# A change to a kernel

A Trainium2 kernel in raw Bass. Each change is traced through the code before it is run; then its result is given, and at the end why.

## The inputs

From the reference program:

~~~python
D_MODEL = 1024
BATCH = 1
SEQ = 256
DEPTH = 2
GRID_W = 64
CTX_LEN = 256
EPS = 1e-6
A_WIDTH = 512
A_CONV = 3
B_HEADS = 4
B_DK = 128
B_DV = 128
B_CONV = 3
B_CHUNK = 64
B_QK = B_HEADS * B_DK
B_VW = B_HEADS * B_DV
IN_EVEN = 3 * A_WIDTH + 2 * B_QK + 2 * B_VW + 4 * B_HEADS
MIX_EVEN = A_WIDTH + B_VW
C_HEADS = 8
C_Q_LORA = 384
C_KV_LORA = 256
C_NOPE = 128
C_ROPE = 64
C_VDIM = 128
C_QBLOCK = 128
IN_ODD = C_Q_LORA + C_KV_LORA + C_ROPE
MIX_ODD = C_HEADS * C_VDIM
ROPE_BASE = 10000.0
P_HEADS = 8
P_NKEYS = 128
P_NEXP = P_NKEYS * P_NKEYS
P_DKEY = 128
P_TOPK = 16
P_BLOCK = 128
N_EVEN = (DEPTH + 1) // 2
N_ODD = DEPTH // 2
kernel_name = 'hybrid_conv_deltanet_mla_peer_dit'
~~~

The reference program's inputs, by name, type and shape:

~~~text
x: float32 [1, 256, 1024]
c: float32 [1, 1024]
ctx: float32 [1, 256, 1024]
c_ctx: float32 [1024]
w_mod: float32 [2, 1024, 6144]
b_mod: float32 [2, 6144]
norm1: float32 [2, 1024]
norm2: float32 [2, 1024]
ev_w_in: float32 [1, 1024, 3600]
ev_a_conv: float32 [1, 3, 512]
ev_qkv_conv: float32 [1, 3, 1536]
ev_a_log: float32 [1, 2, 4]
ev_dt_bias: float32 [1, 2, 4]
ev_o_norm: float32 [1, 128]
ev_w_out: float32 [1, 1024, 1024]
od_w_in: float32 [1, 1024, 704]
od_q_norm: float32 [1, 384]
od_kv_norm: float32 [1, 256]
od_w_uq: float32 [1, 384, 1536]
od_w_ukv: float32 [1, 256, 2048]
od_w_out: float32 [1, 1024, 1024]
p_w_q: float32 [2, 1024, 1024]
p_keys: float32 [2, 8, 2, 128, 64]
p_u: float32 [2, 16384, 1024]
p_v: float32 [2, 16384, 1024]
norm_f: float32 [1024]
~~~

## The kernel

This version passes the check below. Parts that the changes do not touch are left out, as marked.

~~~python
from contextlib import ExitStack
import numpy as np
import concourse.bass as bass
from concourse import mybir
F32 = mybir.dt.float32
U32 = mybir.dt.uint32
ALU = mybir.AluOpType
ACT = mybir.ActivationFunctionType
AX = mybir.AxisListType.X
P = 128
D = 1024
KT = D // P
# ... lines 13 to 20 left out
PH = 8
# ... lines 22 to 32 left out
NBANK = 8
NBANK_FIRST = 6
NBANK_SUMS = 4
# ... lines 36 to 89 left out
def qkv_groups(s, g):
    if s:
        yield from blank(2)
        g.extend(("ht", "m0", t, h) for t in (2 * s, 2 * s + 1) for h in range(2))
# ... lines 94 to 118 left out
def mixer_groups(s, g):
    tiles = (2 * s, 2 * s + 1)
# ... lines 121 to 139 left out
    if s == 0:
        g += [("ht", "p0", 0, h) for h in range(2)] + [("q0a",), ("s0", 0, 0)]
        g += [("ht", "p0", 1, h) for h in range(2)] + [("q0b",), ("q0", 0, 2)]
# ... lines 143 to 145 left out
    else:
        g += [("ht", "p0", t, h) for t in tiles for h in range(2)]
# ... lines 148 to 162 left out
def early_groups(g):
    g.append(("mcol",))
    for t in EARLY_TILES:
        g += [("ht", "m1", t, h) for h in range(2)] + [("lkv", t)] + ([("lq", t)] if t >= 2 else [])
# ... lines 167 to 177 left out
def attention_groups(g):
    g += [("ht", "m1", 3, h) for h in range(2)] + [("lkv", 3), ("lq", 3), ("ckvT", 3)]
# ... lines 180 to 182 left out
    for u in range(HC, UNITS + 3):
# ... lines 184 to 186 left out
        if u == TURN_STEP:
            g += [("ht", "p1", 2, h) for h in range(2)]
        g += [(n, v) for n, v in (("pT", u - 2), ("oT", u - 3)) if HC <= v < UNITS]
def late_groups(g):
    pair = lambda t, j: [("q1", t, j)] + [("s1", t, j, p) for p in range(2)]
    g += [("out1", 3, 0)] + pair(2, 1) + [("out1", 3, 1)] + pair(2, 2) + pair(2, 3)
    g += [("ht", "p1", 3, h) for h in range(2)]
    for j in range(4):
        g += pair(3, j)
def group_names():
    first = [("ht", "m0", t, h) for t in (0, 1) for h in range(2)]
# ... lines 198 to 231 left out
def build(nc, T, out):
    with ExitStack() as ctx:
# ... lines 234 to 264 left out
        ps = ctx.enter_context(nc.psum_tensor("ps", [P, 8, 512], F32))
# ... lines 266 to 322 left out
        S = area(27648, 2, 512)
# ... lines 324 to 405 left out
        GROUPS = group_names()
        N_FIRST = GROUPS.index(("ht", "m0", 2, 0))
        product = Order(sem("product_done"), GROUPS)
        bank_free = [sem(f"bank_free{b}") for b in range(NBANK)]
        w_landed = [sem(f"w_landed{i}") for i in range(4)]
        w_ab_landed = sem("w_ab_landed")
        half_landed = [sem(f"half_landed{i}") for i in range(4)]
        x_landed = sem("x_landed")
        consts_landed = sem("consts_landed")
        c_landed = sem("c_landed")
        row_landed = [sem(f"mod_bias_landed{i}") for i in range(4)]
        mod_done = sem("mod_chunk_done")
        mod_taken = sem("mod_chunk_taken")
        rows_stored = [sem(f"mod_rows_stored{i}") for i in range(2)]
        bc_names = [("g0", 0), ("g0", 1), ("p0", 0), ("p0", 1), ("keys0", 0), ("keys0", 1),
                    ("m1",), ("lat",), ("g1",), ("p1",), ("keys1",), ("pg0",), ("pg1",), ("nf",)]
        bc_landed = {n: sem("landed_" + "_".join(map(str, n))) for n in bc_names}
        act_steps = sem("act_steps")
        dve_steps = sem("dve_steps")
        norm_events = ([(n, t) for s in range(2) for n in ("m0", "p0") for t in (2 * s, 2 * s + 1)]
                       + [("m1", t) for t in range(NTOK)] + [("p1", t) for t in (2, 3)]
                       + [("f", t) for t in (2, 3)])
        ssq_ready = Order(sem("ssq_ready"), norm_events)
        h_ready = Order(sem("h_ready"), norm_events)
        silu_c = sem("silu_c_ready")
        rows_ready = sem("mod_rows_ready")
        rows_zero = sem("mod_rows_zeroed")
        sums_zero = sem("mod_sums_zeroed")
        column_done = sem("mod_column_turned")
        column_taken = sem("mod_column_taken")
        xa_conv = Order(sem("xa_scaled"), [(s, b) for s in range(2) for b in range(4)])
        conv_ready = Order(sem("conv_ready"), [(s, j) for s in range(2) for j in range(6)])
        centre_ready = Order(sem("centre_tap_ready"), [(s, j) for s in range(2) for j in range(6)])
        gate_taken = Order(sem("gate_block_copied"), [(s, b) for s in range(2) for b in range(4)])
        eps_ready = sem("eps_ready")
        silu_ready = Order(sem("qkv_silu_ready"), [(s, j) for s in range(2) for j in range(6)])
        square_ready = Order(sem("qk_square_ready"), [(s, j) for s in range(2) for j in range(4)])
        qk_ready = sem("qk_normed")
        ya_ready = sem("y_a_ready")
        sp_act = sem("softplus_act")
        sp_dve = sem("softplus_dve")
        pq = [(q, d) for q in range(4) for d in range(2)]
        by_chunk = [(k, k + 2) for k in range(2)]
        lg_ready = [Order(sem(f"lg_ready{k}"), [(q, d) for q in by_chunk[k] for d in range(2)]) for k in range(2)]
        a_ready = [Order(sem(f"a_ready{k}"), by_chunk[k]) for k in range(2)]
        intra_ready = [Order(sem(f"intra_ready{k}"), [(q, d) for q in by_chunk[k] for d in range(2)]) for k in range(2)]
        xy_ready = [Order(sem(f"xy_ready{k}"), [(n, q, lv) for q in by_chunk[k]
                                                for lv in BLOCK_LEVELS for n in "XY"])
                    for k in range(2)]
        bm_ready = [Order(sem(f"level_ready{k}"), [(q, lv) for q in by_chunk[k] for lv in BLOCK_LEVELS[1:]])
                    for k in range(2)]
        xzero_ready = [Order(sem(f"inverse_zeros_ready{k}"), by_chunk[k]) for k in range(2)]
        kd_ready = Order(sem("kd_ready"), pq)
        r_ready = Order(sem("r_ready"), pq)
        s_ready = Order(sem("state_ready"), ["zero"] + pq)
        osq_ready = Order(sem("o_square_ready"), list(range(NTOK)))
        yb_ready = Order(sem("y_b_ready"), list(range(NTOK)))
        x_ready = Order(sem("x_ready"), [("m0", t) for t in range(NTOK)] + [("p0", t) for t in range(NTOK)]
                        + [("m1", t) for t in (2, 3)] + [("p1", t) for t in (2, 3)])
        LATENTS = [("lkv", 0), ("lkv", 1), ("lkv", 2), ("lq", 2), ("lkv", 3), ("lq", 3)]
        lsq_ready = Order(sem("latent_square_ready"), LATENTS)
        lat_ready = Order(sem("latent_ready"), LATENTS)
        late_names = ["kv1", "ukv", "q_1", "uq_n", "uq_r", "uq_n3", "uq_r3", "ukv_3", "out1_0", "out1_1", "q1_0", "q1_1", "q1_2"]
        late_landed = {n: sem(f"w_{n}_landed") for n in late_names}
        qr_ready = Order(sem("q_rope_ready"), [2, 3])
        nmax_ready = Order(sem("row_max_ready"), list(range(2 * HC)))
        pexp_ready = Order(sem("exp_ready"), list(range(2 * HC)))
        prob_ready = Order(sem("prob_ready"), list(range(HC, 2 * HC)))
        merged_max = sem("merged_max_ready")
        alpha_ready = sem("old_share_ready")
        stored = sem("stored")
        slot_landed = [sem(f"slot_landed{k}") for k in range(RING)]
        slot_free = sem("slot_free")
        dots_ready = sem("dots_ready")
        coef_ready = sem("coef_ready")
        diag_ready = sem("diag_ready")
        ranked = sem("head_ranked")
        gmax_ready = sem("gate_max_ready")
        gexp_ready = sem("gate_exp_ready")
# ... lines 485 to 490 stand in the diff
        for i, name in enumerate(GROUPS):
            if name in FIXED_BANK:
# ... lines 493 to 498 stand in the diff
                bank = (i - (N_FIRST if i < N_ATTENTION else N_LATE)) % NBANK_SUMS
# ... lines 500 to 505 stand in the diff
            bank, before = place_of[name]
            if before:
                pe.wait_ge(bank_free[bank], before)
            return ps[:, bank, :]
        def in_bank(eng, name):
            eng.wait_ge(product.sem, product.count(name))
            return ps[:, bank_of(name), :]
        def free_bank(ins, name):
            ins.then_inc(bank_free[bank_of(name)], 1)
# ... lines 515 to 522 stand in the diff
        load_at, slot_uses, last_use = {}, [0] * 4, [None] * 4
        for name, last, slot in LOADS:
            slot_uses[slot] += 1
            load_at[name] = (slot, slot_uses[slot], last_use[slot])
            last_use[slot] = last
        def weight_slot(slot):
            return area(20480, 4096) if slot == 3 else wring[:, slot * 4096:(slot + 1) * 4096]
        def weights(eng, name):
            slot, use, _ = load_at[name]
            eng.wait_ge(w_landed[slot], 16 * use)
            return weight_slot(slot)
        def load_weight(sp, name, src):
            slot, _, before = load_at[name]
            if before is not None and before[0] == "mod":
                sp.wait_ge(mod_done, MODS.index(before[1:]) + 1)
            elif before is not None:
                sp.wait_ge(product.sem, product.count(before))
            k, n = src.shape[1], src.shape[2]
            dst = weight_slot(slot)[:, 0:k * n].rearrange("p (k n) -> p k n", k=k)
            sp.dma_start(dst, src).then_inc(w_landed[slot], 16)
        half_at = [name for name, _ in HALF_LOADS]
        def half_slot(i):
            return wring[:, (i % 4) * 2048:(i % 4 + 1) * 2048]
        def load_half(sp, i):
            c, half = half_at[i]
            if i >= 4:
                sp.wait_ge(product.sem, product.count(HALF_LOADS[i - 4][1]))
            else:
                sp.wait_ge(product.sem, product.count((("out0", 1, 1), ("q0", 0, 3))[i // 2]))
            if c == 6:
                src = T["ev_w_in"][512 * half:512 * half + 512, 3072:3584].rearrange("(k p) n -> p k n", p=P)
                dst = half_slot(i).rearrange("p (k n) -> p k n", k=4)
            else:
                src = ktiles(T["ev_w_in"], 512 * c + 256 * half, 512 * c + 256 * half + 256)
                dst = half_slot(i).rearrange("p (k n) -> p k n", k=KT)
            sp.dma_start(dst, src).then_inc(half_landed[i % 4], 16)
        def half_weights(eng, c, half):
            i = half_at.index((c, half))
            eng.wait_ge(half_landed[i % 4], 16 * (i // 4 + 1))
            return half_slot(i)
        def w_in_block(eng, s, c, b):
            if s == 0:
                w = weights(eng, ("w_in", c)).rearrange("p (k n) -> p k n", k=KT)
                return w[:, :, b * P:(b + 1) * P]
            w = half_weights(eng, c, b // 2).rearrange("p (k n) -> p k n", k=KT)
            return w[:, :, (b % 2) * P:(b % 2 + 1) * P]
        def ktiles(w, lo, hi):
            return w.rearrange("(k p) n -> p k n", p=P)[:, :, lo:hi]
        def heads(ap):
            return ap.rearrange("p (h c) -> p h c", h=HB)
        def over_heads(matrix):
            return matrix.unsqueeze(1).broadcast_to((P, HB, P))
        def over_blocks(bank):
            return bank.rearrange("p (u c) -> p u c", c=HALF)
        def by_dir(mat):
            return mat.rearrange("p (d h) c -> p d h c", d=2)
        def over_units(masks):
            return masks.unsqueeze(2).broadcast_to((P, 2, HB, HALF))
        def level_masks(lv):
            return block_mask(1 + 2 * BLOCK_LEVELS.index(lv), 2)
        block_ident = block_mask(0, 1)
        turned_masks = block_mask(NMASK - 2, 2)
        def corner(full, i, j):
            return full.rearrange("p d (h c) -> p (d h) c", h=HB)[rows_of(i), :, rows_of(j)]
        def xf_free(eng, q):
            if q % 2:
                for d in range(2):
                    for n in ("KK", "QK"):
                        taken(eng, (n, q, d))
            else:
                eng.wait_ge(product.sem, product.count(("D", q + 1, 1)))
        def per_head(col):
            return col.unsqueeze(2).broadcast_to((P, HB, P))
        def tok(t):
            return slice(t * P, (t + 1) * P)
        def unit(q, d):
            s, k = q // 2, q % 2
            return 2 * s + (k if d == 0 else 1 - k)
        INCL = (GE, LE)
        SUM_TO = (LE, GE)
# ... lines 603 to 619 left out
        def norm_pe(pe, stage, t, src):
            pe.wait_ge(h_ready.sem, h_ready.count((stage, t)))
            for half in range(2):
                name = ("ht", stage, t, half)
# ... lines 624 to 628 left out
        def norm_take(eng, copy, stage, t, half, slot, dst=None):
            bank = in_bank(eng, ("ht", stage, t, half))
            free_bank(copy((hT if dst is None else dst)[:, 4 * half:4 * half + 4, tok(slot)], bank.rearrange("p (k t) -> p k t", k=4)),
                      ("ht", stage, t, half))
# ... lines 633 to 637 left out
        def modulated_act(act, s, t):
            act.wait_ge(column_taken, N_COLUMNS)
            bank = in_bank(act, ("ht", "m0", t, 0))
# ... lines 641 to 643 left out
            free_bank(last, ("ht", "m0", t, 0))
        def modulated_dve(dve, s, t):
            dve.wait_ge(column_taken, N_COLUMNS)
            bank = in_bank(dve, ("ht", "m0", t, 1))
# ... lines 648 to 652 left out
            free_bank(last, ("ht", "m0", t, 1))
# ... lines 654 to 783 left out
        def mixer_dve(dve, s):
# ... lines 785 to 798 left out
            def chunk(q):
# ... lines 800 to 806 left out
                elif s:
# ... lines 808 to 982 left out
        def mixer_pe(pe, s):
# ... lines 984 to 1021 left out
            def first_scores():
                w = [weights(pe, ("w_out0", s, c)).rearrange("p (k n) -> p k n", k=KT) for c in range(2)]
                pe.wait_ge(ya_ready, 2)
                banks = {}
                for t in tiles:
                    for c in range(2):
                        banks[t, c] = out_bank(pe, ("out0", t, c))
                        accumulate(banks[t, c], [(m["ya"][:, k, tok(t)], w[c][:, k, :]) for k in range(4)], True, False)
# ... lines 1030 to 1032 left out
                for t in tiles:
                    taken(pe, ("ybT", t))
                    for c in range(2):
                        product.mark(accumulate(banks[t, c], [(m["yb"][:, k, tok(t)], w[c][:, 4 + k, :])
                                                              for k in range(4)], False, True), ("out0", t, c))
                w = weights(pe, ("w_q0", s, 0)).rearrange("p (k n) -> p k n", k=KT)
                for t, name in ((0, ("q0a",)), (1, ("q0b",))):
                    norm_pe(pe, "p0", t, m["hx2"][:, t, :])
                    for half in range(2):
                        taken(pe, ("ht", "p0", t, half))
# ... lines 1043 to 1177 left out
            for t in tiles:
                for half in range(2):
                    taken(pe, ("ht", "p0", t, half))
# ... lines 1181 to 1195 left out
        def qkv_pe(pe, s):
# ... lines 1197 to 1205 left out
            for t in tiles:
                for half in range(2):
                    taken(pe, ("ht", "m0", t, half))
# ... lines 1209 to 1481 left out
        def mod_dve(dve, n):
            V = nc.vector
            dve.wait_ge(row_landed[n % 4], 32 * sum(1 + is_gain(m) for m in range(n % 4, n + 1, 4)))
# ... lines 1485 to 1508 left out
        def first_block(block):
# ... lines 1510 to 1516 left out
                for n in range(N_COLUMNS):
                    load_mod(n)
                sp.dma_start(w_ab, ktiles(T["ev_w_in"], 3584, 3600)).then_inc(w_ab_landed, 16)
                sp.wait_ge(x_landed, 16)
                sp.dma_start(x[:, 2:4, :], T["x"].rearrange("(t p) d -> p t d", p=P)).then_inc(x_landed, 16)
                for c in W_IN_ORDER:
                    load_weight(sp, ("w_in", c), ktiles(T["ev_w_in"], c * 512, (c + 1) * 512))
                for n in range(N_COLUMNS, len(MODS)):
                    load_mod(n)
                mixer_dma(sp, 0)
            @block.gpsimd
            def _(pool):
                nc.gpsimd.memset(eps_col, EPS).then_inc(eps_ready, 1)
                nc.gpsimd.memset(straight[:, 0:4 * P], 0.0).then_inc(rows_zero, 1)
                nc.gpsimd.memset(diag[:, 0:4, :], 0.0).then_inc(rows_zero, 1)
                pool.dma_start(consts[:, :], T["consts"]).then_inc(consts_landed, 16)
                pool.wait_ge(rows_zero, 2)
                for n in range(4):
                    load_mod_rows(pool, n)
                pool.dma_start(iota16[:, :], T["iota16"]).then_inc(consts_landed, 16)
                pool.dma_start(conv_w[:, :, :], T["conv_w"]).then_inc(consts_landed, 16)
                pool.dma_start(alog, T["a_log"].partition_broadcast(P)).then_inc(consts_landed, 16)
                pool.dma_start(dtb, T["dt_bias"].partition_broadcast(P)).then_inc(consts_landed, 16)
                pool.dma_start(ogain, T["o_norm"].partition_broadcast(P)).then_inc(consts_landed, 16)
                for n in range(len(MODS)):
                    pool.wait_ge(rows_ready, n + 1)
                    store_mod_rows(pool, n)
                    if n:
                        wait_stored(pool, n - 1) if n > 1 else pool.wait_ge(rows_stored[0], 32)
                    if n and n + 3 < len(MODS):
                        if n <= N_COLUMNS:
                            pool.wait_ge(column_done, n)
                        load_mod_rows(pool, n + 3)
                wait_stored(pool, len(MODS) - 1)
            @block.scalar
            def _(act):
                act.wait_ge(c_landed, 16)
                nc.scalar.activation(sT, sTin, ACT.Silu).then_inc(silu_c, 1)
                act.wait_ge(eps_ready, 1)
                for t in range(2):
                    norm_act(act, "m0", t, hbuf0[0][:, t, :], (x_landed, 16))
                for t in range(2):
                    modulated_act(act, 0, t)
                act.wait_ge(consts_landed, 6 * 16)
                whole(qkv_act(act, 0))
                beside(mixer_act(act, 0), rest_act(act, 0))
            @block.vector
            def _(dve):
                nc.vector.memset(ps[:, 6:8, 0:P], 0.0).then_inc(sums_zero, 1)
                for t in range(2):
                    norm_scale_dve(dve, t, hbuf0[0][:, t, :])
                for n in range(N_COLUMNS):
                    mod_dve(dve, n)
                    column_dve(dve, n)
                for t in range(2):
                    modulated_dve(dve, 0, t)
                dve.wait_ge(consts_landed, 6 * 16)
                whole(qkv_dve(dve, 0))
                dve.sem_inc(slot_free, RING)
                dve_step(nc.vector.memset(S[:, :, :], 0.0))
                dve.sem_inc(s_ready.sem, 1)
                s_ready.done += 1
                beside(mixer_dve(dve, 0), rest_dve(dve, 0), lambda n: mod_dve(dve, n))
            @block.tensor
            def _(pe):
                pe.wait_ge(silu_c, 1)
                pe.wait_ge(sums_zero, 1)
                mod_pe(pe, 0)
                pe.wait_ge(consts_landed, 6 * 16)
                for t in range(2):
                    norm_pe(pe, "m0", t, hbuf0[0][:, t, :])
                for n in range(1, N_COLUMNS):
                    keep_busy(5, 4)
                    mod_pe(pe, n)
                    column_pe(pe, n - 1)
                keep_busy(5, 4)
                column_pe(pe, N_COLUMNS - 1)
                keep_busy(5, 4)
                whole(qkv_pe(pe, 0))
# ... lines 1596 to 1602 stand in the diff
        VALUES_SLOT = 6144 // (2 * D)
        def sums_pool(pool, G, par, k, table):
            pool.wait_ge(slot_free, G * TOPK + k + 1)
            if G == 0 and k == KEYS_SLOT:
                pool.wait_ge(product.sem, product.count(("s0", 1, 3)))
            if G == 4 * PH and k == VALUES_SLOT:
                pool.wait_ge(product.sem, product.count(("oT", UNITS - 1)))
            nc.gpsimd.indirect_dma_start(
                ring[:, k % RING, :], None, table,
                bass.IndirectOffsetOnAxis(ap=expert_cur[:, par, k:k + 1], axis=0),
            ).then_inc(slot_landed[k % RING], 16)
        def sums_of_heads_pool(pool, heads, table):
            for G in heads:
                pool.wait_ge(ranked, G + 1)
                for k in range(TOPK):
                    sums_pool(pool, G, G % 2, k, table)
        def sums_act(act, G, par, j):
            g = slice(j * GRP, (j + 1) * GRP)
            act.wait_ge(dots_ready, G * GROUPS_OF_HEAD + j + 1)
            act_step(nc.scalar.activation(acts[:, par, g], dots[:, par, g], ACT.Gelu))
            act_step(*[nc.scalar.activation(coef[:, par, k:k + 1], acts[:, par, k:k + 1], ACT.Copy,
                                            scale=gate_cur[:, par, k:k + 1])
                       for k in range(j * GRP, (j + 1) * GRP)])
            for k in range(j * GRP, (j + 1) * GRP):
                nc.scalar.activation(diag[:, k % RING, :], const(IDENT), ACT.Copy,
                                     scale=coef[:, par, k:k + 1]).then_inc(diag_ready, 1)
        def gate_exp_act(act, G):
            act.wait_ge(gmax_ready, G + 1)
            nc.scalar.activation(gate_exp[:, :], best[:, :], ACT.Exp, bias=gate_stat[:, 0:1],
                                 accum_out=gate_stat[:, 1:2]).then_inc(gexp_ready, 1)
        def head_act(act, G, par, rank_next, between=lambda: None):
            act.wait_ge(ranked, G + 1)
            for j in range(GROUPS_OF_HEAD):
                if j in STAGE_AT:
                    between()
                sums_act(act, G, par, j)
                if j == 1 and rank_next:
                    gate_exp_act(act, G + 1)
        def tile_summed(eng, T_):
            eng.wait_ge(slot_free, (T_ + 1) * SLOTS + RING)
        def tile_sum_act(act, T_, place):
            tile_summed(act, T_)
            for i in range(2):
                nc.scalar.copy(place.rearrange("p (a b) -> p a b", a=2)[rows_of(i)], sum_of(T_, i, 1 - i)).then_inc(
                    peer_crossed, 1)
        def tile_sum_dve(dve, T_, place):
            tile_summed(dve, T_)
            for i in range(2):
                nc.vector.tensor_copy(straight.rearrange("p (a b) -> p a b", a=2)[rows_of(i)], sum_of(T_, i, i)).then_inc(
                    peer_straight, 1)
            dve.wait_ge(peer_straight, 2 * T_ + 2)
            dve.wait_ge(peer_crossed, 2 * T_ + 2)
            dve_step(nc.vector.tensor_tensor(place, place, straight[:, :], ALU.add))
        def tile_open_pe(pe, T_):
            if T_ == 0:
                sum_banks_taken(pe, uses_first)
                pe.wait_ge(mod_taken, len(MODS))
            elif T_ == 5:
                for name in GROUPS[-NBANK_SUMS:]:
# ... lines 1662 to 1667 stand in the diff
            pe.wait_ge(peer_crossed, 2 * T_ + 2)
            pe.wait_ge(peer_straight, 2 * T_ + 2)
        def head_pe(pe, G, between=lambda: None):
            for j in range(GROUPS_OF_HEAD):
                if j in STAGE_AT:
                    between()
                opens = j == 0 and G % PH == 0
                if opens:
                    tile_open_pe(pe, G // PH)
                pe.wait_ge(diag_ready, G * TOPK + GRP * j + GRP)
                for c in range(2):
                    for i in range(2):
                        for s in range(GRP):
                            slot, o = (GRP * j + s) % RING, (i + s) % 2
                            last = nc.tensor.matmul(ps[rows_of(o), sum_bank(G // PH, i, c), :],
                                                    diag[rows_of(i), slot, rows_of(i)],
                                                    ring[rows_of(i), slot, D + 512 * c:D + 512 * c + 512],
                                                    start=opens, stop=True, skip_group_check=True)
                last.then_inc(slot_free, GRP)
        def scores_of(G):
            if G >= 4 * PH:
                return score1[G // PH - 2][:, G % PH, :]
            return area(16384 + G * 256, 256)
        def rank_dve(G, par):
            V, step = nc.vector, dve_step
            both = [(p, scores_of(G)[:, p * NKEY:(p + 1) * NKEY], score_left[:, p * NKEY:(p + 1) * NKEY])
                    for p in range(2)]
            square = cand[:, :].rearrange("p (a b) -> p a b", a=TOPK)
            across = (P, 2, TOPK, TOPK)
            step(*[V.max(top_val[:, p, 0:8], cur) for p, cur, _ in both])
            yield
            step(*[V.max_index(top_idx[:, p, 0:8], top_val[:, p, 0:8], cur) for p, cur, _ in both],
                 *[V.match_replace(left, top_val[:, p, 0:8], cur, -3e38) for p, cur, left in both])
            yield
            step(*[V.max(top_val[:, p, 8:16], left) for p, _, left in both])
            yield
            step(*[V.max_index(top_idx[:, p, 8:16], top_val[:, p, 8:16], left) for p, _, left in both],
                 V.tensor_tensor(square, top_val[:, 0, :].unsqueeze(2).broadcast_to((P, TOPK, TOPK)),
                                 top_val[:, 1, :].unsqueeze(1).broadcast_to((P, TOPK, TOPK)), ALU.add))
            yield
            step(V.max(best[:, 0:8], cand[:, :]))
            yield
            step(V.max_index(best_pos[:, 0:8], best[:, 0:8], cand[:, :]),
                 V.match_replace(cand_left[:, :], best[:, 0:8], cand[:, :], -3e38),
                 V.tensor_scalar(gate_stat[:, 0:1], best[:, 0:1], -1.0, None, ALU.mult))
            yield
            step(V.max(best[:, 8:16], cand_left[:, :]))
            dve_step.eng.sem_inc(gmax_ready, 1)
            yield
            step(V.max_index(best_pos[:, 8:16], best[:, 8:16], cand_left[:, :]))
            yield
            step(V.tensor_scalar(pos_ab[:, 0, :], best_pos[:, :], 4, None, ALU.logical_shift_right),
                 V.tensor_scalar(pos_ab[:, 1, :], best_pos[:, :], 15, None, ALU.bitwise_and))
            yield
            step(V.tensor_tensor(onehot[:, :, :, :], iota16[:, :].unsqueeze(1).unsqueeze(1).broadcast_to(across),
                                 pos_ab[:, :, :].unsqueeze(3).broadcast_to(across), ALU.is_equal))
            yield
            step(V.tensor_tensor(onehot[:, :, :, :], onehot[:, :, :, :],
                                 top_idx[:, :, :].unsqueeze(2).broadcast_to(across), ALU.mult))
            yield
            step(V.tensor_reduce(sel_ab[:, :, :], onehot[:, :, :, :], AX, ALU.add))
            yield
            dve_step.eng.wait_ge(gexp_ready, G + 1)
            step(V.scalar_tensor_tensor(out=expert_cur[:, par, :], in0=sel_ab[:, 0, :],
                                        scalar=float(NKEY), in1=sel_ab[:, 1, :], op0=ALU.mult, op1=ALU.add),
                 V.reciprocal(gate_stat[:, 2:3], gate_stat[:, 1:2]))
            yield
            step(V.tensor_scalar(gate_cur[:, par, :], gate_exp[:, :], gate_stat[:, 2:3], None, ALU.mult))
            dve_step.eng.sem_inc(ranked, 1)
            yield
        RANK_FROM = 9
        RANK_EARLY = TOPK - RANK_FROM
        RANK_STEPS = 14
        STAGE_AT = range(TOPK // GRP)
        SUM_AT = 3
        RANKS = [rank_dve(G, G % 2) for G in range(6 * PH)]
        def rank_steps(rank, first, last):
            for _ in range(first, last):
                next(rank)
        def head_dve(dve, G, place, rank_next, rank_after, between=lambda starts: None, sum_before=lambda: None):
# ... lines 1748 to 1764 left out
        def heads_dve(dve, heads, between=lambda starts: None, at_head=lambda G: None):
            first, last = heads[0] // PH, heads[-1] // PH
            ranks = {G: RANKS[G] for G in heads}
            for G in heads:
                T_ = G // PH
                at_head(G)
                head_dve(dve, G, tile_place(T_), ranks.get(G + 1), ranks.get(G + 2), between,
                         (lambda: tile_sum_dve(dve, T_ - 1, tile_place(T_ - 1))) if T_ > first and G % PH == 0
                         else (lambda: None))
            tile_sum_dve(dve, last, tile_place(last))
        def tile_place(T_):
            return hx2[:, T_, :] if T_ < NTOK else hx2_1[T_ - 2]
# ... lines 1777 to 1798 left out
        def by_part(stages):
# ... lines 1800 to 1802 left out
            def between(starts):
# ... lines 1804 to 1807 left out
                elif opened[0]:
# ... lines 1809 to 1811 left out
        def weave_at(G):
            return sum(G >= first for first in EARLY_AT)
# ... lines 1814 to 1818 left out
        def turned_act(act, t):
            taken(act, ("mcol",))
            bank = in_bank(act, ("ht", "m1", t, 0))
# ... lines 1822 to 1825 left out
            free_bank(last, ("ht", "m1", t, 0))
        def turned_dve(dve, t):
            taken(dve, ("mcol",))
            bank = in_bank(dve, ("ht", "m1", t, 1))
# ... lines 1830 to 1834 left out
            free_bank(last, ("ht", "m1", t, 1))
        def latent_pe(pe, name, t):
            taken(pe, ("ht", "m1", t, 0))
# ... lines 1838 to 1842 left out
            yield
            taken(pe, ("ht", "m1", t, 1))
            product.mark(accumulate(bank[:, 0:n], pairs[4:8], False, True), (name, t))
        LATENT_PLACE = {"lkv": (QL, KVL, 0), "lq": (0, QL, 1)}
        def latent_act(act, name, t):
            lo, n, i = LATENT_PLACE[name]
            bank = in_bank(act, (name, t))
            col = slice(2 * t + i, 2 * t + i + 1)
            act_step(nc.scalar.activation(lat[t][:, lo:lo + n], bank[:, 0:n], ACT.Square, accum_out=lssq[:, col]))
            if name == "lkv":
                for at in range(QL + KVL, QL + KVL + (2 if t < 2 else 1) * ROPE, ROPE):
                    act_step(nc.scalar.copy(lat[t][:, at:at + ROPE], bank[:, KVL:KVL + ROPE]))
            lsq_ready.mark(nc.scalar.activation(lrst[:, col], lssq[:, col], ACT.Sqrt, bias=eps_col, scale=1.0 / n),
                           (name, t))
        def rope(dve, dst, src, t, nh, tmp, last_read=None):
            V = nc.vector
            s4, d4 = (v.rearrange("p (h a b n) -> p h a b n", h=nh, a=2, b=2) for v in (src, dst))
            cs = [rope_cs[:, t - 2, i].unsqueeze(1).broadcast_to((P, nh, 2, 16)) for i in range(2)]
            tmps = [tmp[:, i, 0:nh * 32].rearrange("p (h a n) -> p h a n", h=nh, a=2) for i in range(4)]
            parts = [(0, 0), (1, 1), (1, 0), (0, 1)]
            ins = [V.tensor_tensor(tmps[i], s4[:, :, :, b, :], cs[c], ALU.mult) for i, (b, c) in enumerate(parts)]
            if last_read is None:
                dve_step(*ins)
            else:
                free_bank(ins[-1], last_read)
                dve_step(*ins[:-1])
                taken(dve, last_read)
            dve_step(V.tensor_tensor(d4[:, :, :, 0, :], tmps[0], tmps[1], ALU.subtract),
                     V.tensor_tensor(d4[:, :, :, 1, :], tmps[2], tmps[3], ALU.add))
        def latent_dve(dve, name, t):
            lo, n, i = LATENT_PLACE[name]
            dve.wait_ge(lsq_ready.sem, lsq_ready.count((name, t)))
            r = lrst[:, 2 * t + i:2 * t + i + 1]
            dve_step(nc.vector.reciprocal(r, r))
            bank = in_bank(dve, (name, t))
            free_bank(nc.vector.scalar_tensor_tensor(out=lat[t][:, lo:lo + n], in0=bank[:, 0:n], scalar=r,
                                                     in1=lat_gain[:, lo:lo + n], op0=ALU.mult, op1=ALU.mult), (name, t))
            taken(dve, (name, t))
            if name == "lkv" and t >= 2:
                kr, kr2 = (lat[t][:, at:at + ROPE] for at in (QL + KVL, QL + KVL + ROPE))
                rope(dve, kr, kr, t, 1, ktmp)
                dve_step(nc.vector.tensor_copy(kr2, kr))
            assert lat_ready.events[lat_ready.done] == (name, t)
            lat_ready.done += 1
            dve.sem_inc(lat_ready.sem, 1)
        def turn_latent_pe(pe, name, t):
            TR = nc.tensor.transpose
            source = {"ckvT": "lkv", "cqT": "lq"}[name]
            pe.wait_ge(lat_ready.sem, lat_ready.count((source, t)))
            lo, n, _ = LATENT_PLACE[source]
            bank = out_bank(pe, (name, t))
            for k in range(n // P):
                last = TR(bank[:, k * P:(k + 1) * P], lat[t][:, lo + k * P:lo + (k + 1) * P], const(IDENT))
            if name == "ckvT":
                last = TR(bank[:, 256:384], lat[t][:, QL + KVL:], const(IDENT))
            product.mark(last, (name, t))
        def turn_latent_act(act, name, t):
            bank = in_bank(act, (name, t))
            if name == "ckvT":
                act_step(nc.scalar.copy(krT[:, tok(t)], bank[:, 256:384]))
                free_bank(nc.scalar.copy(ckvT[t], by_tokens(bank[:, 0:256])), (name, t))
            else:
                free_bank(nc.scalar.copy(cqT[t], by_tokens(bank[:, 0:384])), (name, t))
        def ukv_of(pe, t):
            return late_weights(pe, *(("ukv_3", w_ukv_3) if t == 3 else ("ukv", w_ukv)), 2)
        def keys_pe(pe, t, g):
            taken(pe, ("ckvT", t))
            w = ukv_of(pe, t)
            bank = out_bank(pe, ("kn", t, g))
            for i in range(4):
                c = (4 * g + i) * P
                last = accumulate(bank[:, i * P:(i + 1) * P], [(w[:, k, c:c + P], ckvT[t][:, k, :]) for k in range(2)])
            product.mark(last, ("kn", t, g))
        def keys_take(eng, copy, t, g):
            free_bank(copy(knT[:, 4 * g:4 * g + 4, tok(t)], by_tokens(in_bank(eng, ("kn", t, g)))), ("kn", t, g))
        def values_pe(pe, t, c):
            w = ukv_of(pe, t)
            bank = out_bank(pe, ("v", t, c))
            product.mark(accumulate(bank, [(ckvT[t][:, k, :], w[:, k, D + 512 * c:D + 512 * c + 512])
                                           for k in range(2)]), ("v", t, c))
# ... lines 1923 to 1928 stand in the diff
                    product.mark(nc.tensor.matmul(out_bank(pe, ("mcol",))[:, 0:32], mod_rows1, const(IDENT)[0:32, 0:32],
                                                  start=True, stop=True), ("mcol",))
                yield from blank(3)
                norm_pe(pe, "m1", t, xn[t])
                yield
                yield
                for name in ("lkv", "lq") if t >= 2 else ("lkv",):
                    yield from latent_pe(pe, name, t)
                    yield
                yield from blank(2)
                for name in ("ckvT", "cqT") if t >= 2 else ("ckvT",):
                    turn_latent_pe(pe, name, t)
                yield
                yield
                for g in range(2):
                    keys_pe(pe, t, g)
                    yield
                for c in range(2):
                    values_pe(pe, t, c)
                    yield
        def early_act(act, tiles):
            copy = nc.scalar.copy
            for t in tiles:
                if t == 0:
                    free_bank(copy(small[:, 800:832], in_bank(act, ("mcol",))[:, 0:32]), ("mcol",))
                norm_act(act, "m1", t, xn[t], (x_ready.sem, x_ready.count(("p0", max(t, 1)))))
                yield from blank(3)
                turned_act(act, t)
                yield
                yield
                for name in ("lkv", "lq") if t >= 2 else ("lkv",):
                    yield
                    latent_act(act, name, t)
                    yield
                yield from blank(2)
                for name in ("ckvT", "cqT") if t >= 2 else ("ckvT",):
                    turn_latent_act(act, name, t)
                yield
                yield
                for g in range(2):
                    keys_take(act, copy, t, g)
                    yield
                for c in range(2):
                    values_take(act, copy, t, c)
                    yield
        def early_dve(dve, tiles):
            dve.wait_ge(bc_landed["lat",], 48)
            for t in tiles:
                yield
                norm_scale_dve(dve, t, xn[t], "m1")
                yield
                yield
                turned_dve(dve, t)
                yield
                yield from blank(3)
                for name in ("lkv", "lq") if t >= 2 else ("lkv",):
                    latent_dve(dve, name, t)
                    yield
                    yield
                yield
                yield
                for g in range(2):
                    yield
                for c in range(2):
                    yield
                dve.wait_ge(product.sem, product.count(("v", t, 1)))
        SC = float(NOPE + ROPE) ** -0.5
        def nope_pe(pe, t, g):
            taken(pe, ("cqT", t))
            w = late_weights(pe, *(("uq_n3", w_uq_n3) if t == 3 else ("uq_n", w_uq_n)), 3)
            bank = out_bank(pe, ("qn", t, g))
            for i in range(4):
                c = (4 * g + i) * P
                last = accumulate(bank[:, i * P:(i + 1) * P], [(w[:, k, c:c + P], cqT[t][:, k, :]) for k in range(3)])
            product.mark(last, ("qn", t, g))
        def rope_pe(pe, t):
            taken(pe, ("cqT", t))
            w = late_weights(pe, *(("uq_r3", w_uq_r3) if t == 3 else ("uq_r", w_uq_r)), 3)
            bank = out_bank(pe, ("qr", t))
            product.mark(accumulate(bank, [(cqT[t][:, k, :], w[:, k, :]) for k in range(3)]), ("qr", t))
# ... lines 2009 to 2025 left out
        KEYS_EARLY = 3 * P
        BLANK_QUERIES = 6
        def part_pe(pe):
# ... lines 2029 to 2037 left out
            for s in range(PART_STAGES):
# ... lines 2039 to 2043 left out
                if scores is not None:
                    us = [2 * scores + i for i in range(2)]
                    banks = [out_bank(pe, ("sc", u))[:, 0:KEYS_EARLY] for u in us]
                    for i, u in enumerate(us):
                        nc.tensor.matmul(banks[i], qnT[2][:, u, :], knT[:, u, 0:KEYS_EARLY], start=True, stop=False)
                    for i, u in enumerate(us):
                        product.mark(nc.tensor.matmul(banks[i], qrT[2][rows_of(i), scores, :],
# ... lines 2051 to 2121 left out
        def sums_and_mixer(block):
            table = T["experts0"]
            @block.sync
            def _(sp):
# ... lines 2126 to 2136 left out
                for s in range(2):
                    sp.dma_start(mod_rows1[16 * s:16 * s + 16], mods[1, s, 0:2].rearrange("v (k p) -> (v k) p", p=P)).then_inc(
                        bc_landed["m1",], 16)
# ... lines 2140 to 2175 left out
        def second_block(block):
# ... lines 2177 to 2198 left out
            def _(act):
# ... lines 2200 to 2205 left out
                norm_act(act, "m1", 3, xn[3], (x_ready.sem, x_ready.count(("p0", 3))))
# ... lines 2207 to 2233 left out
                norm_act(act, "p1", 2, hx2_1[2], (x_ready.sem, x_ready.count(("m1", 2))))
# ... lines 2235 to 2252 left out
            def _(dve):
# ... lines 2254 to 2257 left out
                norm_scale_dve(dve, 3, xn[3], "m1")
# ... lines 2259 to 2289 left out
                for c in range(2):
                    residual_half(dve, "out1", "m1", 2, c, gate1, rows1[2])
# ... lines 2292 to 2319 left out
            def _(pe):
# ... lines 2321 to 2324 left out
                norm_pe(pe, "m1", 3, xn[3])
# ... lines 2326 to 2336 left out
                sums_copied(pe, NTOK - 1)
                new = tok(3)
                banks = [out_bank(pe, ("st", par)) for par in range(2)]
                last = [None, None]
                for i in range(4):
                    at = slice(i * P, (i + 1) * P)
                    for par in range(2):
                        M(banks[par][:, at], qnT[2][:, 2 * i + par, :], knT[:, 2 * i + par, new], start=True, stop=False)
                    for par in range(2):
                        last[par] = M(banks[par][:, at], qrT[2][rows_of(par), i, :], krT[rows_of(par), new], start=False,
# ... lines 2347 to 2377 left out
                banks = [out_bank(pe, ("out1", 2, c)) for c in range(2)]
                for par in range(2):
                    taken(pe, ("o3T", par))
                    for c in range(2):
                        w = late_weights(pe, f"out1_{c}", w_out1[c], KT)
                        last = accumulate(banks[c], [(oT[2][:, k, :], w[:, k, :]) for k in range(par, KT, 2)], par == 0,
# ... lines 2384 to 2390 left out
                for u in range(HC, UNITS + 3):
# ... lines 2392 to 2395 left out
                    if u < UNITS and u % 2 == 0:
                        t, pair = 2 + u // HC, (u % HC) // 2
                        banks = [out_bank(pe, ("sc", v)) for v in (u, u + 1)]
                        for i in range(2):
                            M(banks[i], qnT[t][:, u % HC + i, :], knT[:, u % HC + i, :], start=True, stop=False)
                        for i in range(2):
                            product.mark(M(banks[i], qrT[t][rows_of(i), pair, :], krT[rows_of(i), :], start=False,
# ... lines 2403 to 2420 left out
        def q1_pe(pe, t, j):
            if j == 0:
                for half in range(2):
                    taken(pe, ("ht", "p1", t, half))
# ... lines 2425 to 2479 left out
        def late_act(act):
# ... lines 2481 to 2488 left out
            norm_act(act, "p1", 3, hx2_1[3], (x_ready.sem, x_ready.count(("m1", 3))))
# ... lines 2490 to 2504 left out
        def late_dve(dve):
            yield
            residual_half(dve, "out1", "m1", 3, 0, gate1, rows1[3])
# ... lines 2508 to 2512 left out
            residual_half(dve, "out1", "m1", 3, 1, gate1, rows1[3])
# ... lines 2514 to 2632 left out
~~~

## The check

Each version is built for the chip and then run in the instruction-level simulator with its race detector on. The run must end, and the outputs must be finite and agree with the reference within bounds. A version can fail by a data race, a semaphore race, a deadlock, NaN or inf, wrong values, a read of memory that it has not written, or a refusal by the build. The simulator fills memory that was never written with NaN and refuses most reads of bytes that still belong to an earlier tile.

## Change 1, to the kernel above

~~~diff
--- before.py
+++ after.py
@@ -485,6 +485,7 @@
         peer_crossed = sem("peer_crossed_halves_copied")
         peer_straight = sem("peer_straight_halves_copied")
         gated = Order(sem("gated_sum_ready"), [(0, t) for t in range(NTOK)] + [(1, t) for t in (2, 3)])
+        N_EARLY, N_SECOND_EARLY = GROUPS.index(("mcol",)), GROUPS.index(("ht", "m1", 2, 0))
         N_ATTENTION = GROUPS.index(("st", 0))
         N_LATE = GROUPS.index(("out1", 3, 0))
         place_of, uses = {}, [0] * NBANK
@@ -493,6 +494,8 @@
                 bank = FIXED_BANK[name]
             elif i < N_FIRST:
                 bank = i % NBANK_FIRST
+            elif N_EARLY <= i < N_SECOND_EARLY:
+                bank = NBANK_SUMS + (i - N_EARLY) % NBANK_SUMS
             elif N_ATTENTION <= i < N_LATE:
                 bank = (i - N_ATTENTION) % NBANK
             else:
@@ -500,6 +503,8 @@
             place_of[name] = (bank, uses[bank])
             uses[bank] += 1
         uses_first = [sum(place_of[n][0] == bank for n in GROUPS[:N_FIRST]) for bank in range(NBANK)]
+        uses_mixers = [sum(place_of[n][0] == bank for n in GROUPS[:N_EARLY]) for bank in range(NBANK)]
+        uses_early = [sum(place_of[n][0] == bank for n in GROUPS[:N_SECOND_EARLY]) for bank in range(NBANK)]
         def bank_of(name):
             return place_of[name][0]
         def out_bank(pe, name):
@@ -515,8 +520,8 @@
         def taken(eng, name):
             bank, before = place_of[name]
             eng.wait_ge(bank_free[bank], before + 1)
-        def sum_banks_taken(pe, count):
-            for bank in range(NBANK_SUMS, NBANK):
+        def sum_banks_taken(pe, count, banks=range(NBANK_SUMS, NBANK)):
+            for bank in banks:
                 if count[bank]:
                     pe.wait_ge(bank_free[bank], count[bank])
         LOADS = weight_loads()
@@ -1596,7 +1601,7 @@
                 beside(mixer_pe(pe, 0), rest_pe(pe, 0), lambda n: mod_pe(pe, n))
         GROUPS_OF_HEAD = TOPK // GRP
         def sum_bank(T_, i, c):
-            return (0 if T_ == 5 else NBANK_SUMS) + 2 * i + c
+            return (0 if T_ in (2, 5) else NBANK_SUMS) + 2 * i + c
         def sum_of(T_, i, o):
             return ps[rows_of(o), sum_bank(T_, i, 0):sum_bank(T_, i, 0) + 2, :]
         KEYS_SLOT = 12288 // (2 * D)
@@ -1662,6 +1667,10 @@
                     taken(pe, name)
             elif T_ == NTOK:
                 sum_banks_taken(pe, uses)
+            elif T_ == 2:
+                sum_banks_taken(pe, uses_mixers, range(NBANK_SUMS))
+            elif T_ == 3:
+                sum_banks_taken(pe, uses_early)
             else:
                 sums_copied(pe, T_ - 1)
         def sums_copied(pe, T_):
@@ -1923,6 +1932,7 @@
         def values_take(eng, copy, t, c):
             free_bank(copy(vatt[t][:, 512 * c:512 * c + 512], in_bank(eng, ("v", t, c))), ("v", t, c))
         def early_pe(pe, tiles):
+            sums_copied(pe, max(tiles))
             for t in tiles:
                 if t == 0:
                     pe.wait_ge(bc_landed["m1",], 32)
~~~

### Trace

1. Hunks in order.
   - The constants `N_EARLY` (index of `("mcol",)`) and `N_SECOND_EARLY` (index of `("ht","m1",2,0)`) are new.
   - Groups in `[N_EARLY, N_SECOND_EARLY)` take banks 4..7 instead of 0..3.
   - `uses_mixers` and `uses_early` are per-bank use counts up to those two indices.
   - `sum_banks_taken` gains a `banks` argument, defaulting to 4..7.
   - `sum_bank` puts tile 2's sums in banks 0..3, beside tile 5's.
   - `tile_open_pe` gets branches for `T_` 2 and 3 that replace `sums_copied(T_ - 1)`.
   - `early_pe` begins with `sums_copied(pe, max(tiles))`.

2. Group placement. The first early group has `i = N_EARLY` and gets bank 4+0. The next three get 5, 6 and 7, and the fifth returns to 4. A group at `N_SECOND_EARLY` falls to `(i - N_FIRST) % 4`, one of 0..3. The test stands after `i < N_FIRST` and before the attention test. Each group still records `place_of[name] = (bank, uses[bank])` before the increment. Do `out_bank`, `taken` and `free_bank` agree on the new bank? All of them read `place_of`, and the consumers (`turned_act`, `latent_act`, `keys_take`) go through `in_bank`, so writers and readers move together.

3. Order of definition. `place_of` is filled before the two new count lists, and `GROUPS` exists at that point. `GROUPS.index(("mcol",))` is found because `early_groups` appends it; `("ht","m1",2,0)` comes from the loop over `EARLY_TILES`, and `early_act` and `early_pe` treat tile 2 as an early tile. The counts are cumulative from zero, as `bank_free` is, so mixer uses lie inside `uses_early`.

4. Addresses of tile 2's sums. With `T_ = 2`, `sum_bank` gives 0+2i+c: banks 0,1 for i=0 and 2,3 for i=1. `head_pe` writes `sum_bank(G // PH, i, c)`, and `tile_sum_act` and `tile_sum_dve` read through `sum_of(T_, ...)`, which uses the same function. For G = 16..23 both sides are on 0..3; for G = 24 both return to 4..7. The row tiles i=0 and i=1 still write different banks, which is what the Trainium skill (PSUM page) asks of two row tiles. The first writes of the tile carry `start=opens`, so `has_written` bits left by mixer groups are cleared bank by quadrant.

5. Opening tile 2. The old wait was `sums_copied(pe, 1)`, protecting banks 4..7. Tile 2 no longer writes those, so the copies of tile 1 in 4..7 may still run beside its matmuls in 0..3. The new danger is a mixer group's reader still in 0..3. `sum_banks_taken(pe, uses_mixers, range(NBANK_SUMS))` waits on each bank 0..3 for every free counted in `GROUPS[:N_EARLY]`. Those increments come from the consumer's last reading instruction, so the reads have ended. This closes the data hazard.

6. Could that wait hang? It needs every group before `mcol` issued on the tensor queue ahead of head 16, j=0, and released without help from later matmuls. In `head_pe`, `between()` runs before `tile_open_pe`, so work drained at that stage is ahead. `weave_at` counts entries of `EARLY_AT`, and tiles 0 and 1 have 2*8 heads to hold the second mixer. `EARLY_AT`, the body of `by_part` and the last yields of `mixer_pe` are left out. Tile 2's own scores have to exist before head 16 can be ranked, which puts most of that mixer earlier, but tile 3's scores are not shown. No printed line shows a cycle.

7. Early groups in 4..7 against tile 1. Their first `out_bank` waits only on `bank_free`, which sums do not increment. Could `mcol` overwrite sums of tile 1 not yet copied? `early_pe` starts with `sums_copied(pe, max(tiles))`. For tiles 0 and 1 that is `peer_crossed >= 4` and `peer_straight >= 4`, the two copies each of tiles 0 and 1. It precedes `mcol` on the tensor queue. The name `N_SECOND_EARLY` at tile 2 fits a call with tiles (0, 1); the call itself is left out.

8. Can the added wait block those copies? They need `slot_free >= 2*SLOTS + RING`, met by tile 1's last matmuls, already issued once early work begins in tile 2. `norm_act` for tile 0 already waits on `("p0", 1)`, that is, tile 1's finished result. If early work starts at j=0 of head 16, the wait stands where the old `sums_copied(1)` stood, just before the first slots are freed. So the vector engine reaches its copy with the same ring space as before.

9. Opening tile 3. The sums return to 4..7, and the old `sums_copied(2)` is gone. Tile 2's sums are in 0..3, so reading them beside tile 3's writes shares no bank. What remains in 4..7 is early groups, for which `sum_banks_taken(pe, uses_early)` waits; tile 1's copies were waited for in step 7, earlier on the same queue. The wait needs both early tiles fully issued by head 24, j=0. Counting yields in `early_pe`, tiles 0 and 1 take 3+2+2+2+2+2+2 = 15 each, about 30 steps, and a tile of sums offers many more stages than that. No hang follows.

10. Second early part in 0..3. `early_pe` for tile 2 waits `sums_copied(2)`, counts of 6, before its `ht` writes. The copy on the vector side is issued in head 24, through `sum_before`. The tensor queue waiting there frees no slots meanwhile, but the removed wait for the same copies stood at tile 3's opening. The wait is also implied by `x_ready ("p0", 2)`. Later groups in 0..3 follow on the same queue.

11. Later tiles. `T_ == NTOK` still takes `uses` on 4..7, now with the early counts included. The attention groups carry `before` values that include them too. The second block waits `sums_copied(pe, NTOK - 1)` before its `st` banks, protecting tile 3's sums in 4..7. Tile 5 still names the last four groups. `peer_*` and `slot_free` keep their producers and only greater-or-equal waits, so no semaphore gains a rival increment.

12. Weighing. The riskiest new access is `mcol` and its neighbours written to banks 4..7 after tile 1, closed by `sums_copied(pe, max(tiles))`. The other is tile 2's sums in 0..3, closed by the `uses_mixers` wait. Every removed wait has a replacement matching the new banks. The residual risk is a hang if the unseen weave leaves a mixer group after head 16; the printed lines do not show that. The forecast is a pass.

Verdict before the run: it passes the check (chance of passing: 79 in 100).

### Result

The version passed the check. It also gave the right result on a Trainium2 chip.

## Why change 1 passed

A near version failed with a data race:

~~~text
PsumBankConflict: PSUM bank conflict (core 0): Activation READ(ps) and the earlier PE WRITE(ps) both use PSUM bank 4, partitions 0-31, and nothing orders them: the earlier instruction is PE instruction #1946 and engine Activation is only synchronized with PE instructions through #1933.
Prior Instruction I-8297 :  PE Matmult wait:S[diag_ready]>=6 out=[dt.float32@ps_set+2048:[[4096, 64], [1, 512]]] in=[dt.float32@arena_set+9216:[[28672, 64], [1, 512]], dt.float32@diag_set+512:[[1024, 64], [1, 64]]] start_tensor_calc=False stop_tensor_calc=True tile_size=(64, 64) tile_position=(0, 0) 
[cut]
~~~

From that version to this one:

~~~diff
--- before.py
+++ after.py
@@ -486,5 +486,5 @@
         peer_straight = sem("peer_straight_halves_copied")
         gated = Order(sem("gated_sum_ready"), [(0, t) for t in range(NTOK)] + [(1, t) for t in (2, 3)])
-        N_SECOND_EARLY = GROUPS.index(("ht", "m1", 2, 0))
+        N_EARLY, N_SECOND_EARLY = GROUPS.index(("mcol",)), GROUPS.index(("ht", "m1", 2, 0))
         N_ATTENTION = GROUPS.index(("st", 0))
         N_LATE = GROUPS.index(("out1", 3, 0))
@@ -495,6 +495,6 @@
             elif i < N_FIRST:
                 bank = i % NBANK_FIRST
-            elif i < N_SECOND_EARLY:
-                bank = NBANK_SUMS + (i - N_FIRST) % NBANK_SUMS
+            elif N_EARLY <= i < N_SECOND_EARLY:
+                bank = NBANK_SUMS + (i - N_EARLY) % NBANK_SUMS
             elif N_ATTENTION <= i < N_LATE:
                 bank = (i - N_ATTENTION) % NBANK
@@ -504,4 +504,5 @@
             uses[bank] += 1
         uses_first = [sum(place_of[n][0] == bank for n in GROUPS[:N_FIRST]) for bank in range(NBANK)]
+        uses_mixers = [sum(place_of[n][0] == bank for n in GROUPS[:N_EARLY]) for bank in range(NBANK)]
         uses_early = [sum(place_of[n][0] == bank for n in GROUPS[:N_SECOND_EARLY]) for bank in range(NBANK)]
         def bank_of(name):
@@ -1668,5 +1669,5 @@
                 sum_banks_taken(pe, uses)
             elif T_ == 2:
-                sum_banks_taken(pe, uses_first, range(NBANK_SUMS))
+                sum_banks_taken(pe, uses_mixers, range(NBANK_SUMS))
             elif T_ == 3:
                 sum_banks_taken(pe, uses_early)
~~~

The place most easily broken was the sharing of banks 4..7 while tiles 0 and 1 still sum there: `sum_bank` gives `NBANK_SUMS + 2 * i + c`, and a group's `out_bank` waits only on `bank_free`, which sums never increment. The bound `N_EARLY <= i` keeps it right. Mixer groups from `N_FIRST` up to `N_EARLY` fall to the `else` and stay in 0..3, apart from any in `FIXED_BANK`. Early groups enter 4..7 only behind `sums_copied(pe, max(tiles))`, and tile 2's sums enter 0..3 only behind the `uses_mixers` wait.

The near version had `elif i < N_SECOND_EARLY`, sending mixer groups into 4..7 too. The message's PE write is at `ps_set+2048`, bank 4, with `wait:S[diag_ready]>=6`; since a head adds 16, that is head 0, tile 0. Activation read bank 4 knowing PE only through #1933, while the write was #1946. The read is cut off; likely it was the consumer of a mixer group placed in bank 4. Tile 0's opening waited on `uses_first`, which counts only `GROUPS[:N_FIRST]`.

The deciding rule comes from the message and the skill's PSUM page: two engines may not access one bank and quadrant unordered. This version passed in the simulator and, in its own run, on a chip.

The trace in hindsight. Step 2's placement decided it; steps 5 and 7 checked the waits at the changes of owner: the `uses_mixers` wait before tile 2's sums, and `sums_copied` before `mcol`. The recounts hold: copies of 4 and 6 in steps 7 and 10, 15 printed yields per early tile in step 9. Step 2 gave the placement but did not say what the lower bound `N_EARLY` prevents for the mixer groups. Steps 6, 8, 9 and 10 rest partly on left-out lines (`EARLY_AT`, `by_part`, the call of `early_pe`). The pass settles step 6's open doubt of a hang, for this weave.

To carry over. When groups are moved into PSUM banks that another accumulation also uses, check both ends of the moved index range against the lifetime of that accumulation, and check that a wait covers each change of owner of the banks.
